# A change to a kernel

A Trainium2 kernel in Tile. Each change is traced through the code before it is run; then its result is given, and at the end why.

## The inputs

From the reference program:

~~~python
D_MODEL = 1024
BATCH = 1
SEQ = 256
DEPTH = 1
CHUNK = 64
D_CONV = D_MODEL
CONV_WIDTH = 31
D_SGU = D_MODEL
SGU_BLOCK = 128
SGU_GROUPS = 8
SGU_GROUP_DIM = D_SGU // SGU_GROUPS
D_IN = 2 * D_CONV + 2 * D_SGU + 2 * D_MODEL
SPLITS = (D_CONV, 2 * D_CONV, 2 * D_CONV + 2 * D_SGU, 2 * D_CONV + 2 * D_SGU + D_MODEL)
N_EXPERTS = 32
TOP_K = 4
D_EXPERT = D_MODEL
SWIGLU_LIMIT = 7.0
SWIGLU_ALPHA = 1.702
MOE_BLOCK = 128
LN_EPS = 1e-5
DEEPNORM_ALPHA = float((2 * DEPTH) ** 0.25)
DEEPNORM_BETA = float((8 * DEPTH) ** -0.25)
DEPTH_2 = 2
N_MIXERS = 2
N_POOL_LAYERS = (DEPTH_2 + 1) // 2
N_GDN_LAYERS = DEPTH_2 // 2
PLE_DIM = 256
D_FF = 4 * D_MODEL
POOL_WINDOWS = (2, 4, 8, 16)
N_POOL_GROUPS = len(POOL_WINDOWS)
POOL_GROUP = D_MODEL // N_POOL_GROUPS
GDN_HEADS = 8
GDN_HEAD_DIM = 128
GDN_KEY_DIM = GDN_HEADS * GDN_HEAD_DIM
GDN_VAL_DIM = GDN_HEADS * GDN_HEAD_DIM
GDN_CONV_DIM = 2 * GDN_KEY_DIM + GDN_VAL_DIM
CONV_WIDTH_2 = 4
RMS_EPS = 1e-6
L2_EPS = 1e-6
def setup_inputs(seed=0):
    out = dict(first_inputs(seed))
    for name, value in second_inputs(seed + 1).items():
        if name != "x":
            out[name + "_2"] = value
    return out
def setup_inputs(seed=0):
    import zlib
    import numpy as np
    out = dict(_drawn_inputs(seed))
    spreads = {}
    factors = {'b_mod': 4.473,
     'b_in': 8.0,
     'conv_b': 8.0,
     'ln_a_g': 8.0,
     'ln_a_b': 33.121,
     'b_a': 23.851,
     'ln_v_g': 8.0,
     'ln_v_b': 38.342,
     'b_s': 7.676,
     'b_b': 25.721,
     'b_out': 8.0,
     'b_router': 22.125,
     'b_gu': 8.0,
     'b_dn': 8.0,
     'post2_b': 3.048,
     'pool_b_2': 4.198,
     'gdn_norm_w_2': 25.824,
     'ple_gate_b_2': 8.0}
    for name, (base, spread) in spreads.items():
        noise = np.random.default_rng([zlib.crc32(name.encode()), seed]).standard_normal(out[name].shape)
        drawn = base * np.exp(spread * noise) if base else spread * noise
        out[name] = __import__('jax').numpy.asarray(drawn.astype(out[name].dtype))
    for name, factor in factors.items():
        out[name] = (out[name] * factor).astype(out[name].dtype)
    return out
~~~

## The kernel

This version passes the check below. Parts that the changes do not touch are left out, as marked.

~~~python
from contextlib import ExitStack, nullcontext
from itertools import chain, cycle
import concourse.bass as bass
import concourse.tile as tile
from concourse import mybir
from concourse.bass import ds
from concourse._compat import with_exitstack
F32 = mybir.dt.float32
F32R = mybir.dt.float32r
I32 = mybir.dt.int32
U32 = mybir.dt.uint32
AF = mybir.ActivationFunctionType
OP = mybir.AluOpType
AX = mybir.AxisListType
PSUM = bass.MemoryType.PSUM
T = 256
D = 1024
KT = 8
# ... lines 19 to 21 left out
N_ALL = 31
# ... lines 23 to 33 left out
NO = 3
# ... lines 35 to 40 left out
def dram(ap, offset, steps):
    return bass.AP(tensor=ap.tensor, offset=ap.offset + offset, ap=steps)
def fin(g):
    for _ in g:
        pass
class K:
    def __init__(self, tc, ins, out, ctx, dbg=None):
# ... lines 48 to 51 left out
        self.wp = ctx.enter_context(tc.tile_pool(name="wp", bufs=6))
        self.s8p = ctx.enter_context(tc.tile_pool(name="s8p", bufs=7))
        self.ps = ctx.enter_context(tc.tile_pool(name="ps", bufs=1, space=PSUM))
# ... lines 55 to 59 left out
        return self.ps.tile(shape, F32, name=self.uid("pb"), tag="bank", bufs=4)
    def dbank(self, shape):
        return self.ps.tile(shape, F32, name=self.uid("pd"), tag="pgu", bufs=4)
    def t(self, pool, shape, dt=F32, tag=None, bufs=None):
        n = self.uid(tag or "t")
        kw = {}
        if bufs is not None:
            kw["bufs"] = bufs
        return pool.tile(shape, dt, name=n, tag=tag or n, **kw)
    def s8(self, shape, dt=F32):
        return self.s8p.tile(shape, dt, name=self.uid("a8"), tag="s8")
    def s4(self, shape, dt=F32):
        return self.s4p.tile(shape, dt, name=self.uid("a4"), tag="s4")
    def s2(self, shape, dt=F32):
        return self.s2p.tile(shape, dt, name=self.uid("a2"), tag="s2")
    def split2(self, src, shape):
        nc = self.nc
        h, l = self.s2(shape, F32R), self.s2(shape, F32R)
        self.copied = nc.scalar.copy(h, src).ins
        self.halved = nc.vector.tensor_tensor(l, src, h.bitcast(F32), op=OP.subtract).ins
        return h, l
# ... lines 81 to 127 left out
    def split(self, pool, src, shape, tag, bufs=1, eng="a"):
# ... lines 129 to 149 left out
    def fm_steps(self, ps, wh, wl, xh, xl, n=2):
# ... lines 151 to 157 left out
    def dense_fm(self, ap, base, C, c0, xh, xl, ahead=None):
        w = self.wload(ap, base, C, 0, KT, c0, 256) if ahead is None else None
        ps = self.dbank([128, 2, T])
        for f in range(2):
            ws = self.wsplit(w[:, :, f * 128:f * 128 + 128]) if ahead is None else ahead[f]
# ... lines 163 to 166 left out
        for (tt, h), acc in accs.items():
# ... lines 168 to 174 left out
    def dense_tm(self, ap, base, C, c0, xh, xl, bias=None, c0b=0, bank=None, late=False):
# ... lines 176 to 182 left out
        for kc in range(0, KT, 4):
            w = self.wload(ap, base, C, kc * 128, 4, c0, 512)
            for a in range(0, 4, 2):
                ws = self.wsplit(w[:, a:a + 2])
# ... lines 187 to 237 left out
        ps = self.bank([128, 512])
# ... lines 239 to 265 left out
    def _phase_a(self, st, keep):
        nc, tc, i = self.nc, self.tc, self.i
        pa = self.pa = st.enter_context(tc.tile_pool(name="pa", bufs=1))
        self.hl = st.enter_context(tc.tile_pool(name="hla", bufs=3))
# ... lines 270 to 276 left out
        for tt in range(TT):
# ... lines 278 to 296 left out
        for tt in range(TT):
# ... lines 298 to 300 left out
        hh = self.s8([128, KT, T], F32R)
# ... lines 302 to 309 left out
        W = 6 * D
# ... lines 311 to 326 left out
        for j in range(4):
            pg, pv = self.dbank([128, 2, T]), self.dbank([128, 2, T])
# ... lines 329 to 361 left out
        for tt in range(TT):
# ... lines 363 to 368 left out
        ws = self.s4([128, 8, 128], F32)
# ... lines 370 to 420 left out
        for o, c0 in ((gb, 5), (ga, 4)):
            for j in range(4):
                p = self.dense_fm(i["w_in"], 0, W, c0 * D + j * 256, hh, hl)
                for f in range(2):
                    k = 2 * j + f
                    gate = nc.scalar.activation(o[:, k], p[:, f], AF.Sigmoid,
                                                bias=b_in[:, c0 * 8 + k:c0 * 8 + k + 1]).ins
# ... lines 428 to 440 left out
        for tt in range(TT):
# ... lines 442 to 448 left out
        for tt, pss in enumerate(rows):
# ... lines 450 to 454 left out
        ah = self.s8([128, KT, T], F32R)
        al = self.s8([128, KT, T], F32R)
# ... lines 457 to 492 left out
        keep.update(x1=x1, h2h=h2h, h2l=h2l)
# ... lines 494 to 500 left out
        s2 = []
        for tt in range(TT):
# ... lines 503 to 510 left out
        for tt in range(TT):
# ... lines 512 to 532 left out
        for tt in range(TT):
# ... lines 534 to 538 left out
    def route_consts(self):
        nc, i, c, E = self.nc, self.i, self.const, 32
        N = E
# ... lines 542 to 548 left out
        for cap in (128, 64, 32):
# ... lines 550 to 558 left out
        self.lg = self.t(c, [128, TT, E], F32, "lg")
# ... lines 560 to 568 left out
    def top4(self, pl, tt):
        nc, sm, N = self.nc, self.sm, 32
        br = self.rt[1]
        lg, W, M = self.lg[:, tt], self.W[:, tt], self.M[:, tt]
        nc.vector.tensor_tensor(lg, pl, br, op=OP.add)
# ... lines 574 to 588 left out
        nc.scalar.activation(ex, m8[:, 0:4], AF.Exp, bias=nm, accum_out=es)
# ... lines 590 to 594 left out
    def route(self, pb, p1, first):
        nc, sm = self.nc, self.sm
        E = N = 32
        wr, br, iota1, pcol = self.rt
        lg, W, M = self.lg, self.W, self.M
        iotaE = self.iotaE
        self.show("lg", lg)
        self.show("Wt", W)
        for tt in range(TT):
            pp = self.bank([128, N])
            if tt:
                nc.tensor.matmul(pp, self.ones, M[:, 0], start=True, stop=False)
            nc.tensor.matmul(pp, self.upper, M[:, tt], start=tt == 0, stop=True)
            nc.vector.scalar_tensor_tensor(p1[:, tt], pp, 1.0, M[:, tt], op0=OP.add, op1=OP.mult)
        pc = self.bank([N, E + 32])
        for tt in range(TT):
            nc.tensor.matmul(pc[:, :E], self.ones[:, :N], M[:, tt, :E], start=tt == 0, stop=tt == 1)
        for tt in range(TT):
# ... lines 613 to 615 left out
        nc.vector.scalar_tensor_tensor(key, pc[:, :E], 32.0, iotaE[:N, :E], op0=OP.mult, op1=OP.subtract)
# ... lines 617 to 620 left out
        nc.vector.scalar_tensor_tensor(kc, cc, 32.0, pcol, op0=OP.mult, op1=OP.subtract)
# ... lines 622 to 626 left out
        PP = self.t(pb, [N, 2, E], F32, "PP")
# ... lines 628 to 632 left out
        fin(first)
        pT = self.t(pb, [N, 2, T], F32, "pTr")
        tab = self.t(pb, [128, 4, TT, E], F32, "tab")
        def permute(z, pos, less=None):
            pr = self.bank([128, 2, TT, E])
            for tt in range(TT):
                for q in range(2):
                    x = pT[:, 1] if q else pos
# ... lines 641 to 645 left out
        def by_rank():
# ... lines 647 to 650 left out
            nc.vector.tensor_copy(pT, ptp)
            permute(0, pT[:, 0])
        def leftovers():
# ... lines 654 to 676 left out
            pos = self.s4([N, T])
            nc.vector.tensor_scalar(pos, pT[:, 0], base, None, op0=OP.subtract)
            less = self.s4([N, 128])
# ... lines 680 to 686 left out
        return pT, PP, eid, tab, by_rank, leftovers
    def onehot(self, oh, ow, pos, wt, r, cap, tts=range(TT)):
        nc = self.nc
        for tt in tts:
            nc.vector.tensor_scalar(oh[:, tt], self.iotas[128][:, :cap], pos[:, tt, r:r + 1], None, op0=OP.is_equal)
            nc.vector.tensor_scalar(ow[:, tt], self.iotas[128 if cap == 96 else cap], pos[:, tt, r:r + 1], wt[:, tt, r:r + 1],
# ... lines 693 to 703 left out
    def gathered(self, o, ps, k):
        self.nc.scalar.activation(o, ps, AF.Identity, bias=self.mod[:, 24 + k:25 + k], scale=self.mod[:, 32 + k:33 + k])
    def ex_gu(self, x, e, xe, off, cap):
        nc = self.nc
        n = cap // 32
        x["pg"] = pg = [self.ps.tile([128, 512], F32, name=self.uid("pgu"), tag="pgu", bufs=4) for _ in range(n)]
        for k in range(KT):
# ... lines 711 to 720 left out
            if k == 4 and x.get("n"):
                self.mid = ld.ins
            if k == 6 and x.get("n") == 0:
                x["dn"] = [self.dn_load(self.s8([128, 2, D]), e, 0)]
            if k == 7 and x.get("n") == 0:
                half = [self.dn_half(e, 6), self.dn_half(e, 7)]
                x["dn"] += [self.dn_load(self.s8([128, 2, D]), e, c) for c in (1, 2)] + [half]
                self.mid = self.ld
            for q in range(n if cap == 96 else 1):
                for c in range(4):
                    sl = slice(off, off + cap)
                    if n == 4:
                        o = pg[c]
                    elif n == 2:
                        o = pg[c % 2][64 * (c // 2):64 * (c // 2) + 64]
                    else:
                        o, sl = pg[q][32 * c:32 * c + 32], slice(off + 32 * q, off + 32 * q + 32)
                    nc.tensor.matmul(o, xe[:, k, sl], w[c], start=k == 0, stop=k == KT - 1, skip_group_check=True)
            yield
    def ex_evict(self, x, cap):
        pg = x["pg"]
        n = len(pg)
        x["gs"] = gs = self.s8([128, n * 512]) if n > 2 else self.s4([128, n * 512])
        for c in range(n):
            self.nc.scalar.copy(gs[:, c * 512:c * 512 + 512], pg[c])
    def ex_act(self, x, cap, bg):
        nc, pb, gs = self.nc, self.pb, x["gs"]
        x["act"] = act = self.s4([128, KT, cap])
        nb = len(x["pg"])
        for b in range(nb):
            pt = self.bank([128, 512])
            if cap == 128:
                for f in range(2):
                    for a in range(2):
                        nc.tensor.transpose(pt[:, (2 * f + a) * 128:(2 * f + a) * 128 + 128],
                                            gs[:, a * D + (2 * b + f) * 128:a * D + (2 * b + f) * 128 + 128], self.ident)
            else:
                for f in range(4):
                    nc.tensor.transpose(pt[:, f * 128:f * 128 + 128], gs[:, (4 * b + f) * 128:(4 * b + f) * 128 + 128],
                                        self.ident)
            quads = cap in (32, 96)
            if quads:
                sh = [128, 2, 4, 32]
                p = pt.rearrange("p (q a g c) -> p a g q c", q=4, a=2, g=2)
                bias = lambda a: bg[:, 8 * a:8 * a + 8].rearrange("p (g q) -> p g q", g=2)[:, :, :, None].to_broadcast(sh)
                av = act.rearrange("p (g q) c -> p g q c", g=2)[:, :, :, 32 * b:32 * b + 32]
            else:
                nf = 256 // cap
                sh = [128, nf, cap]
                p = pt.rearrange("p (f a c) -> p a f c", f=nf, a=2)
                bias = lambda a: bg[:, 8 * a + nf * b:8 * a + nf * b + nf, None].to_broadcast(sh)
                av = act[:, nf * b:nf * b + nf]
            g = self.t(pb, sh, F32, "eg", bufs=2)
            u = self.t(pb, sh, F32, "eu", bufs=2)
            s = self.t(pb, sh, F32, "esg", bufs=2)
            flat = lambda t: t.rearrange("p a b c -> p (a b c)" if quads else "p a b -> p (a b)")
            nc.vector.tensor_tensor(g, p[:, 0], bias(0), op=OP.add)
            nc.vector.tensor_tensor(u, p[:, 1], bias(1), op=OP.add)
            nc.vector.tensor_scalar(flat(g), flat(g), 7.0, None, op0=OP.min)
            nc.scalar.activation(flat(s), flat(g), AF.Sigmoid, scale=1.702)
            nc.vector.tensor_scalar(flat(u), flat(u), 7.0, -7.0, op0=OP.min, op1=OP.max)
            nc.vector.scalar_tensor_tensor(flat(u), flat(u), 1.0, flat(g), op0=OP.add, op1=OP.mult)
            nc.vector.tensor_tensor(av, u, s, op=OP.mult)
            yield
    def dn_load(self, w, e, c):
        self.ld = self.nc.sync.dma_start(w, self.i["w_dn"][0, ds(e, 1), c * 256:c * 256 + 256, :]
                               .rearrange("o (a p) f -> p (o a) f", p=128)).ins
        return [w[:, a] for a in range(2)]
    def dn_half(self, e, k):
        w = self.s4([128, D])
        self.nc.sync.dma_start(w, self.i["w_dn"][0, ds(e, 1), k * 128:k * 128 + 128, :].rearrange("o p f -> (o p) f"))
        return w
    def ex_down(self, x, e, cap):
        nc, act = self.nc, x["act"]
        x["pd"] = pd = [self.bank([128, 512]) for _ in range(2 if cap > 64 else 1)]
        for c in range(4):
            w = x["dn"].pop(0) if x.get("dn") else self.dn_load(self.t(next(self.wpools), [128, 2, D], F32, "w"), e, c)
            for a in range(2):
                k = 2 * c + a
                for h in range(2):
                    if cap > 64:
                        o, first, last = pd[h][:cap], k == 0, k == KT - 1
                    elif cap == 64:
                        o, first, last = pd[0][64 * h:64 * h + 64], k == 0, k == KT - 1
                    else:
                        j = 2 * h + a
                        o, first, last = pd[0][32 * j:32 * j + 32], c == 0, c == 3
                    nc.tensor.matmul(o, act[:, k], w[a][:, h * 512:h * 512 + 512], start=first, stop=last,
                                     skip_group_check=True)
            yield
    def ex_scatter(self, x, cap, ow):
        nc, pd = self.nc, x["pd"]
        y = self.s4([128, len(pd) * 512])
        for h, p in enumerate(pd):
            s5 = slice(h * 512, h * 512 + 512)
            rows = slice(0, max(cap, 96) if cap > 64 else 128)
            nc.vector.tensor_tensor(y[rows, s5], p[rows], self.g2[rows, s5] if cap > 64 else self.g2p, op=OP.mult)
        st = self.bank([128, T])
        for tt in range(TT):
            nc.tensor.transpose(st[:, tt * 128:tt * 128 + 128], ow[:, tt], self.ident)
        S = self.t(self.pb, [128, T], F32, "S", bufs=2)
        nc.scalar.copy(S, st)
        yield
        for tt in range(TT):
            for h in range(2):
                po = self.bank([128, 512])
                if cap > 64:
                    p, c0 = slice(0, cap), h * 512
                else:
                    p, c0 = slice(64 * h, 64 * h + 64), 0
                nc.tensor.matmul(po, S[p, tt * 128:tt * 128 + 128], y[p, c0:c0 + 512], start=True, stop=True)
                yt = self.ytok[:, tt, h * 512:h * 512 + 512]
                nc.vector.tensor_tensor(yt, po, yt, op=OP.add)
            yield
    def phase_b(self, keep):
        with ExitStack() as st:
            self.s4p = st.enter_context(self.tc.tile_pool(name="s4b", bufs=5))
            self._phase_b(st, keep)
    def _phase_b(self, st, keep):
        nc, tc, i = self.nc, self.tc, self.i
        E = 32
        pb = self.pb = st.enter_context(tc.tile_pool(name="pb", bufs=1))
        wx = st.enter_context(tc.tile_pool(name="wx", bufs=1))
        self.wpools = cycle([self.wp] * 6 + [wx])
        c4 = lambda: self.s4cp.tile([128, D], F32, name=self.uid("a4"), tag="s4")
        self.early = {(0, KT - 1): [c4, c4], (1, 0): [c4, lambda: self.t(self.pre, [128, D], F32, "lg")]}
        self.h2h, self.h2l = keep["h2h"], keep["h2l"]
# ... lines 848 to 855 left out
        for r, cap in order[1:]:
            if sum(c for _, c in cur) + cap > XC:
# ... lines 858 to 861 left out
        def fetch(u, pos, wt, nxt):
            if u == 1:
                for _ in range(FB):
# ... lines 865 to 869 left out
            for r, cap in units[u]:
                ow = self.t(pb, [128, TT, 128], F32, "ow", bufs=3)
                self.onehot(oh[:, :, off:off + cap], ow, pos, wt, r, cap)
                nxt.append((r, cap, xe, off, ow))
# ... lines 874 to 878 left out
        def first():
# ... lines 880 to 882 left out
            ow = self.t(pb, [128, TT, 128], F32, "ow", bufs=3)
            nxt.append((r, cap, xe, 0, ow))
            ps = [self.bank([128, 4, cap]) for _ in range(2)]
            for tt in range(TT):
                self.onehot(oh[:, :, :cap], ow, p1, self.W, 0, cap, [tt])
# ... lines 888 to 895 left out
        pT, PP, eid, tab, by_rank, leftovers = self.route(pb, p1, first())
        def weave(main, *fills, per=1):
            fills = list(fills)
            for _ in main:
                for _ in range(per):
                    while fills:
                        if next(fills[0], self) is not self:
                            break
                        fills.pop(0)
            for f in fills:
                for _ in f:
                    pass
        bgu = self.s8([E, 2 * D])
        nc.gpsimd.dma_start(bgu, i["b_gu"][0])
        bcol = self.t(pb, [128, 16, E], F32, "bcol")
        bdn = self.s4([E, D])
        nc.gpsimd.dma_start(bdn, i["b_dn"][0])
        ytok = self.ytok = keep["x1"]
        self.g2 = keep["g2"]
        self.g2p = self.t(pb, [128, 512], F32, "g2p")
        def biases():
# ... lines 917 to 921 left out
            nc.vector.tensor_copy(bcol, pbk)
            for h in range(2):
                nc.vector.tensor_copy(self.g2p[64 * h:64 * h + 64], self.g2[64 * h:64 * h + 64, h * 512:h * 512 + 512])
        def start():
            for tt in range(TT):
                for h in range(2):
                    po = self.bank([128, 512])
                    nc.tensor.matmul(po, pT[:E, 1, tt * 128:tt * 128 + 128], bdn[:, h * 512:h * 512 + 512],
# ... lines 930 to 938 left out
        pend, prev, old, left, pre = [start()] + [iter(())] * NO + [others()], None, None, N_ALL, self.pre_c(keep)
        late = []
        for u in range(len(units)):
            items = nxt
            for n, (r, cap, xe, off, ow) in enumerate(items):
                if 2 < left <= NPRE:
                    next(pre, None)
                left -= 1
# ... lines 947 to 950 left out
                x = {"n": N_ALL - 1 - left}
                fills = []
                if prev:
                    fills = [self.ex_act(prev[0], prev[2], prev[4])]
                    if old:
                        fills.insert(0, self.ex_scatter(old[0], old[2], old[3]))
                    else:
                        fills.insert(0, biases())
                    if pend:
                        fills.append(pend.pop(0))
                if n == 0 and u + 1 < len(units):
                    nxt = []
                    pend2 = fetch(u + 1, tab[:, 0], tab[:, 1], nxt)
                    if u:
                        next(pend2)
                    else:
                        fills, pend2 = [pend2], None
                else:
                    pend2 = None
                per = 2 if late else 1
                fills = late[:1] + fills + late[1:]
                late = []
                weave(self.ex_gu(x, e, xe, off, cap), *fills, per=per)
                self.ex_evict(x, cap)
# ... lines 975 to 987 stand in the diff
        self.ple_half(keep["ple_w"], 0)
        n = nc.values_load(self.n_over[0:1, 0:1], min_val=0, max_val=E - 1)
        with tc.For_i(0, n, 1):
            e = nc.sync.value_load(eid[0:1, 1, 0:1], min_val=0, max_val=E - 1)
            bst = self.s4([16, 128])
            nc.sync.dma_start(bst, i["b_gu"][0, ds(e, 1), :].rearrange("o (f p) -> (o f) p", p=128))
            pbt = self.bank([128, 16])
            nc.tensor.transpose(pbt, bst, self.ident[:16, :16])
            bc1 = self.t(pb, [128, 16], F32, "bc1")
            nc.vector.tensor_copy(bc1, pbt)
            oh = self.t(pb, [128, TT, XC], F32R, "oh", bufs=1)
            xe = self.t(pb, [128, KT, XC], F32, "xe", bufs=2)
            ow = self.t(pb, [128, TT, 128], F32, "ow", bufs=3)
            self.onehot(oh[:, :, :128], ow, tab[:, 2], tab[:, 3], 0, 128)
            fin(self.gather(xe, oh, 128))
            x = {}
            fin(self.ex_gu(x, e, xe, 0, 128))
            self.ex_evict(x, 128)
            fin(self.ex_act(x, 128, bc1))
            fin(self.ex_down(x, e, 128))
            fin(self.ex_scatter(x, 128, ow))
            t2 = self.s4([128, 2, TT, E])
# ... lines 1010 to 1015 left out
    def ln_row(self, x, rr, grow, eps=LN_EPS):
# ... lines 1017 to 1024 left out
        nc.vector.scalar_tensor_tensor(x, rr, mv[:, 0:1], grow, op0=OP.subtract, op1=OP.mult)
        nc.scalar.activation(x, x, AF.Copy, scale=r)
    def ln_sum(self, x, rr, sums, grow, brow, junk=None, c=None, acc=None, out=None, behind=None):
# ... lines 1028 to 1033 left out
        self.squared = nc.scalar.activation(junk, rr, AF.Square, bias=nm, accum_out=ss).ins
        with self.after(behind):
            self.centred = nc.vector.scalar_tensor_tensor(c, rr, nm, grow, op0=OP.add, op1=OP.mult).ins
        r = self.rsqrt(ss, 1, LN_EPS, 1.0 / D)
        for s in [slice(0, D)] if out is None else [slice(0, 512), slice(512, D)]:
# ... lines 1039 to 1042 left out
            self.normed = nc.vector.scalar_tensor_tensor(x[:, s], c[:, s], r, brow[:, s], op0=OP.mult, op1=OP.add, **kw).ins
            if out is not None:
                out(s)
    def flip(self, x, tt, xh, xl):
        nc = self.nc
        sl = slice(tt * 128, tt * 128 + 128)
        for k in range(0, KT, 4):
            ps = self.bank([128, 4, 128])
            for a in range(4):
                self.flipped = nc.tensor.transpose(ps[:, a], x[:, tt, (k + a) * 128:(k + a + 1) * 128], self.ident).ins
            kk = slice(k, k + 4)
            nc.scalar.copy(xh[:, kk, sl], ps)
            nc.vector.tensor_tensor(xl[:, kk, sl], ps, xh[:, kk, sl].bitcast(F32), op=OP.subtract)
    def after(self, ins):
        return self.tc.issue_after(ins) if ins is not None else nullcontext()
    def ln_both(self, x, total, grow, brow, beside=None):
        xh, xl = self.s8([128, KT, T], F32R), self.s8([128, KT, T], F32R)
        self.centred = None
        for tt in range(TT):
# ... lines 1062 to 1069 left out
    def ple_load(self, l):
        p = self.s4([128, TT, 256])
        self.nc.gpsimd.dma_start(p, dram(self.i["p_2"], l * T * 256, [[256, 128], [256 * 128, TT], [1, 256]]))
# ... lines 1073 to 1075 left out
        ps = self.bank([128, 2, T])
# ... lines 1077 to 1080 left out
    def ple_proj(self, o, p, w):
# ... lines 1082 to 1088 left out
        for tt, s5, pb in accs:
            nc.scalar.copy(o[:, tt, s5], pb)
    def ple_half(self, w, k):
        self.nc.sync.dma_start(w, dram(self.i["ple_proj_2"], k * 128 * D, [[D, 128], [1, D]]))
    def ple_w(self, l):
        return self.wload(self.i["ple_proj_2"], l * 256 * D, D, 0, 2, 0, D)
    def mlp_ple(self, l, x, xh, xl, pp, first=None, hook=None):
        nc, i = self.nc, self.i
        gb = self.rowcast(i["ple_gate_b_2"][l:l + 1], D)
        def gate():
            for h in range(2):
                s5 = slice(h * 512, h * 512 + 512)
                pss = self.dense_tm(i["ple_gate_w_2"], l * D * D, D, h * 512, xh, xl, bank=self.dbank)
                for tt in range(TT):
                    sg = self.s2([128, 512])
                    nc.vector.tensor_tensor(sg, pss[tt], gb[:, s5], op=OP.add)
                    nc.scalar.activation(sg, sg, AF.Sigmoid)
                    nc.vector.tensor_tensor(pp[:, tt, s5], pp[:, tt, s5], sg, op=OP.mult)
                    nc.vector.scalar_tensor_tensor(pp[:, tt, s5], x[:, tt, s5], ALPHA2, pp[:, tt, s5],
# ... lines 1108 to 1111 left out
        def up(j):
            ps = self.dense_fm(i["mlp_w1_2"], l * D * F, F, j * 256, xh, xl, first if j == 0 else None)
            r = self.s2([128, 2, T])
            nc.scalar.activation(r, ps, AF.Relu)
            nc.vector.tensor_tensor(r, r, r, op=OP.mult)
            return self.split2(r, [128, 2, T])
        def down(j, hh, hl):
            w = self.wload(i["mlp_w2_2"], l * F * D, D, j * 256, 2, 0, D)
            ws = [self.wsplit(w[:, k:k + 1]) for k in range(2)]
            for part in (((0, 0), (0, 1), (1, 0), (1, 1)),) if j < NJ - 1 else (((0, 0), (0, 1)), ((1, 0), (1, 1))):
                for k in range(2):
                    self.mm_tm({p: accs[p] for p in part}, hh, hl, *ws[k], k, 1, j == 0 and k == 0,
                               j == NJ - 1 and k == 1)
        prev = up(0)
        for j in range(1, NJ):
            cur = up(j)
            down(j - 1, *prev)
            prev = cur
# ... lines 1130 to 1133 left out
        down(NJ - 1, *prev)
        def total(tt):
            sums = self.t(self.sm, [128, 2], F32, "lnq")
            for h in range(2):
                s5 = slice(h * 512, h * 512 + 512)
                nc.vector.scalar_tensor_tensor(pp[:, tt, s5], accs[tt, h], 1.0, pp[:, tt, s5], op0=OP.mult, op1=OP.add,
                                               accum_out=sums[:, h:h + 1])
            return sums
        return pp, total
    def pre_c(self, keep):
        nc, i = self.nc, self.i
        c4 = lambda: self.s4cp.tile([128, D], F32, name=self.uid("a4"), tag="s4")
        srcs = ("pool_scale_2", "post2_g", "ln_gain_2", "ln_bias_2")
        rows, pb = self.s4([4, D]), self.s4([1, D])
        for n, name in enumerate(srcs):
            nc.gpsimd.dma_start(rows[n:n + 1], dram(i[name], 0, [[D, 1], [1, D]]))
        psr, pg, bias, lg, lb = c4(), c4(), c4(), self.t(self.pre, [128, D], F32, "lg"), self.t(self.pre, [128, D], F32, "lb")
        nc.gpsimd.dma_start(bias[0:1], dram(i["pool_b_2"], 0, [[D, 1], [1, D]]))
        nc.gpsimd.dma_start(pb, dram(i["post2_b"], 0, [[D, 1], [1, D]]))
        for n, o in enumerate((psr, pg, lg, lb)):
            for h in range(2):
                s5 = slice(h * 512, h * 512 + 512)
                pt = self.bank([128, 512])
                nc.tensor.matmul(pt, self.ident[:4, n:n + 1].to_broadcast([4, 128]), rows[:, s5], start=True, stop=True)
                nc.scalar.copy(o[:, s5], pt)
        nc.vector.tensor_tensor(bias[0:1], bias[0:1], rows[0:1], op=OP.mult)
        nc.vector.scalar_tensor_tensor(bias[0:1], pb, ALPHA2, bias[0:1], op0=OP.mult, op1=OP.add)
        yield
        PT = self.s8([128, 4, 384])
        d = self.s4([128, 2, T], I32)
        nc.gpsimd.iota(d[:, 0], pattern=[[1, T]], base=0, channel_multiplier=-1)
        nc.gpsimd.iota(d[:, 1], pattern=[[1, T]], base=1, channel_multiplier=0)
        m = self.s4([128, 4, T])
        df, rc = m[:, 2], m[:, 3]
        nc.vector.tensor_copy(df, d[:, 0])
        for g in range(4):
            n = 2 << g
            own = PT[:, g, 256:384]
            nc.vector.tensor_scalar(m[:, 0], df, 0.0, None, op0=OP.is_ge)
            nc.vector.scalar_tensor_tensor(m[:, 1], df, float(n), m[:, 0], op0=OP.is_lt, op1=OP.mult)
            nc.vector.tensor_scalar(rc[:, :n], d[:, 1, :n], float(n), None, op0=OP.min)
            nc.vector.reciprocal(rc[:, :n], rc[:, :n])
            nc.vector.scalar_tensor_tensor(own, m[:, 1, :128], 1.0 / n, self.ident, op0=OP.mult, op1=OP.subtract)
            nc.vector.tensor_scalar(PT[:, g, 128:T], m[:, 1, 128:], 1.0 / n, None, op0=OP.mult)
            nc.vector.tensor_copy(PT[:, g, n:128], own[:, n:])
# ... lines 1179 to 1207 stand in the diff
            for a in range(4):
                c = 4 * h + a
                cs, g = slice(c * 128, c * 128 + 128), c // 2
                if tt == 0:
                    nc.tensor.matmul(pp[:, a], r[:, 0, cs], PT[:, g, :128], start=True, stop=True)
# ... lines 1213 to 1229 stand in the diff
        pp = self.s8([128, TT, D])
        ple = self.ple_proj(pp, keep["p0"], pw)
        next(ple)
        sums = [self.t(self.sm, [128, 2], F32, "lnq") for tt in range(TT)]
        s1, junk = self.t(self.sm, [128, 2], F32, "lnq"), self.t(self.s2p, [128, D], F32, "lnj", bufs=1)
        for h in range(2):
            s5 = slice(h * 512, h * 512 + 512)
            nc.scalar.activation(junk[:, s5], r[:, 1, s5], AF.Identity, accum_out=s1[:, h:h + 1])
        self.ln_row(r[:, 0], r[:, 0], keep["post2"])
        sp = [pooled(0, h) for h in range(2)]
# ... lines 1240 to 1250 stand in the diff
        self.ln_sum(rr[:, 1], rr[:, 1], sums[1], *keep["ln00"])
        self.flip(rr, 1, xh, xl)
        return rr, xh, xl, pp
    def gdn_small(self):
        nc, i, c = self.nc, self.i, self.const
        C = 4112
        sm = self.small = {n: self.t(c, s, F32, n) for n, s in
                           (("wba", [128, KT, 16]), ("dtb", [128, 8]), ("ea", [128, 8]), ("norm", [128, 1]))}
        nc.gpsimd.dma_start(sm["wba"], dram(i["gdn_w_in_2"], 4096, [[C, 128], [128 * C, KT], [1, 16]]))
        nc.gpsimd.dma_start(sm["dtb"], dram(i["gdn_dt_bias_2"], 0, [[0, 128], [1, 8]]))
        nc.gpsimd.dma_start(sm["ea"], dram(i["gdn_a_log_2"], 0, [[0, 128], [1, 8]]))
        nc.gpsimd.dma_start(sm["norm"], dram(i["gdn_norm_w_2"], 0, [[1, 128], [1, 1]]))
        for n in ("wbah", "wbal"):
            sm[n] = self.t(c, [128, KT, 16], F32R, n)
        nc.scalar.copy(sm["wbah"], sm["wba"])
        nc.vector.tensor_tensor(sm["wbal"], sm["wba"], sm["wbah"].bitcast(F32), op=OP.subtract)
        sm["conv"] = self.columns(c, None, "conv", [i["gdn_conv_2"].rearrange("o k (c p) -> (o k c) p", p=128)])
    def gdn_consts(self):
        nc, c, tmp = self.nc, self.const, lambda: self.s4([128, 128], I32)
        jp = tmp()
        nc.gpsimd.iota(jp, pattern=[[1, 128]], base=0, channel_multiplier=0)
# ... lines 1272 to 1288 left out
    def gdn_gates(self, pc, xh, xl, out):
        nc, i = self.nc, self.i
        H = 8
        wh, wl, dtb, ea = (self.small[n] for n in ("wbah", "wbal", "dtb", "ea"))
        pl = self.bank([16, T])
        for k in range(KT):
            nc.tensor.matmul(pl, wh[:, k], xh[:, k], start=k == 0, stop=False)
            nc.tensor.matmul(pl, wh[:, k], xl[:, k], start=False, stop=False)
            nc.tensor.matmul(pl, wl[:, k], xh[:, k], start=False, stop=k == KT - 1)
        lt = self.t(pc, [16, T], F32, "lt")
        nc.scalar.copy(lt, pl)
        yield
        pt = self.bank([128, TT, 16])
        for tt in range(TT):
# ... lines 1303 to 1310 left out
        nc.scalar.activation(ax, ax, AF.Ln, bias=1.0)
# ... lines 1312 to 1317 left out
        pg = self.bank([128, 3, 16])
        nc.tensor.matmul(pg[:, 0], self.uinc, gf, start=True, stop=True)
        for c in range(2):
            nc.tensor.matmul(pg[:, 1 + c], self.chs[:, c], gf, start=True, stop=True)
        S = lambda n: self.t(pc, [128, 16], F32, n)
        gc, eg, ed, be = S("gc"), S("geg"), S("ged"), S("gbe")
        nc.vector.tensor_copy(gc, pg[:, 0])
# ... lines 1325 to 1327 left out
        for c in range(2):
            p = slice(64 * c, 64 * c + 64)
            nc.vector.tensor_tensor(ed[p], pg[p, 1 + c], gc[p], op=OP.subtract)
        nc.scalar.activation(ed, ed, AF.Exp)
        gl = self.t(pc, [128, 2, 16], F32, "ggl")
        nc.scalar.activation(gl, pg[:, 1:3], AF.Exp)
        nc.vector.tensor_tensor(be, beta, eg, op=OP.mult)
        DT, DTB = self.s8([128, 16, 128]), self.s8([128, 16, 128])
# ... lines 1336 to 1341 left out
        out.update(beta=beta, eg=eg, ed=ed, be=be, gl=gl, DT=DT, DTB=DTB)
        for q in range(4):
# ... lines 1344 to 1350 left out
            for j in range(4):
                nc.scalar.activation(d[:, j], pt[:, j], AF.Exp, bias=ngc[:, 4 * q + j:4 * q + j + 1])
            nc.vector.tensor_tensor(DTB[:, 4 * q:4 * q + 4], d, rowb(beta, 4 * q), op=OP.mult)
        yield
    def gdn_ops(self, J, bank):
        nc = self.nc
        sh = [128, J, 128]
        def flip(o, a):
# ... lines 1359 to 1361 left out
            if o is not None:
                nc.scalar.copy(o, pt)
# ... lines 1364 to 1369 left out
        def put(WQ, pt, w):
            for c in range(2):
                o = 64 * (c if w else 1 - c)
                nc.scalar.copy(WQ[:, :, c, o:o + 64], pt[:, :, 64 * c:64 * c + 64])
# ... lines 1374 to 1383 left out
    def gdn_front(self, qr, st, pg, xh, xl, conv, gt, feed, more=()):
# ... lines 1385 to 1388 left out
        tl = lambda n, bufs: self.t(pg, sh, F32, "g_" + n, bufs=bufs)
        def proj(which):
            ps = self.dbank([128, 2, T])
            y = self.t(pg, [128, 2, T], F32, "g_y", bufs=2)
# ... lines 1393 to 1409 left out
        def l2n(o, pt):
            scaled(o, pt, self.rsqrt(sumsq(pg, pt, "f"), J, 1e-6, tag="f"))
# ... lines 1412 to 1422 left out
        scaled(q, pt, self.rsqrt(sumsq(pg, pt, "f"), J, 1e-6 * 128.0, 128.0, tag="f"))
# ... lines 1424 to 1427 left out
        nc.vector.tensor_tensor(kb, k, bc(gt["be"]), op=OP.mult)
# ... lines 1429 to 1441 left out
        WQ = st["WQ"] = self.s4([128, J, 2, 128])
        put(WQ, flip(None, q), False)
        yield
    def gdn_back(self, hd, st, pg, o, gl):
# ... lines 1446 to 1449 left out
        tl = lambda n: self.t(pg, sh, F32, "g_" + n, bufs=2)
# ... lines 1451 to 1454 left out
        nc.vector.tensor_tensor(Tm, idb, flip(None, E), op=OP.subtract)
        nc.vector.tensor_tensor(U, idb, E, op=OP.subtract)
        nc.vector.tensor_tensor(E, AT, lm(1), op=OP.mult)
        yield
        for n in range(1, 6):
            nc.scalar.copy(P, pairs(E, Tm))
# ... lines 1461 to 1463 left out
            nc.vector.tensor_tensor(U, U, pairs(P, U), op=OP.subtract)
# ... lines 1465 to 1470 left out
        nc.scalar.copy(u, pairs(U, v))
        yield
        S = None
        for n in range(4):
# ... lines 1475 to 1477 left out
            if n:
                nc.tensor.matmul(p1, WQ[:, tt, c], S, start=True, stop=False, skip_group_check=True)
                vn = self.t(pg, [128, 128], F32, "g_vn", bufs=4)
                nc.vector.tensor_tensor(vn[vr], u[vr, tt], p1[vr], op=OP.subtract)
# ... lines 1482 to 1487 left out
            self.back_pe = nc.tensor.matmul(p1[orow], qk[vr, tt, vr], vn[vr], start=n == 0, stop=True,
                                            skip_group_check=True).ins
            if n < 3:
                S2 = self.t(pg, [128, 128], F32, "g_S", bufs=4)
# ... lines 1492 to 1494 left out
                else:
                    nc.scalar.copy(S2, p3)
                S = S2
            nc.scalar.copy(o[orow, tt], p1[orow])
            yield
        scaled(o, o, self.rsqrt(sumsq(pg, o, "b"), TT, 1e-6, 1.0 / 128))
# ... lines 1501 to 1503 left out
    def _gdn_layer(self, est, x, xh, xl, conv, normw, first):
        nc, tc, i = self.nc, self.tc, self.i
        pg = est.enter_context(self.tc.tile_pool(name="pg", bufs=1))
# ... lines 1507 to 1521 left out
        os = self.s8([128, 16, 128])
        zs = self.s8([128, KT, T])
# ... lines 1524 to 1528 left out
        def gated(h):
# ... lines 1530 to 1536 left out
            nc.scalar.copy(oh[:, h], zs[:, h])
            nc.vector.tensor_tensor(ol[:, h], zs[:, h], oh[:, h].bitcast(F32), op=OP.subtract)
        sts = [{} for _ in range(4)]
        front = lambda q, *more: self.gdn_front(q, sts[q], pg, xh, xl, conv, gt, feed, *more)
        def back(q):
            hs = [self.gdn_back(h, sts[q], pg, os[:, TT * h:TT * h + TT], gt["gl"]) for h in (2 * q, 2 * q + 1)]
# ... lines 1543 to 1548 left out
        def drive(main, nm, fill, nf, skip=0):
            acc, live = 0, True
            for n, _ in enumerate(main):
# ... lines 1552 to 1555 left out
            for _ in fill:
# ... lines 1557 to 1561 left out
        def out(k0):
            w = self.wload(i["gdn_w_out_2"], 0, D, k0 * 128, 2, 0, D)
            ws = [self.wsplit(w[:, k:k + 1]) for k in range(2)]
            for part in [[(t, h)] for t in range(TT) for h in range(2)] if k0 < 6 else [[(t, 0), (t, 1)] for t in range(TT)]:
                for k in range(2):
                    self.mm_tm({p: accs[p] for p in part}, oh, ol, *ws[k], k0 + k, 1, k0 + k == 0, k0 + k == 7)
                yield
        fin = lambda *gs: [None for g in gs for _ in g]
        f = front(0, zproj(0))
        for n, _ in enumerate(self.gdn_gates(pg, xh, xl, gt)):
            for _ in range(GS[n]):
                next(f)
        for _ in range(FE):
# ... lines 1575 to 1578 left out
        oh = self.s8([128, KT, T], F32R)
        ol = self.s8([128, KT, T], F32R)
        fin(heads(range(6)))
        accs = {}
        def last():
            accs.update({(tt, h): self.dbank([128, 512]) for tt in range(TT) for h in range(2)})
            for k0 in (0, 2):
                yield from out(k0)
            for _ in range(NP):
# ... lines 1588 to 1590 left out
        with tc.issue_after(self.back_pe):
            fin(rest)
        fin(heads((6, 7)), out(6))
        rr = self.s8([128, TT, D])
# ... lines 1595 to 1604 left out
    def phase_c0(self, keep):
        nc = self.nc
        self.s4p = self.s4cp
        with self.tc.tile_pool(name="hlc", bufs=3) as self.hl, self.tc.tile_pool(name="s2a", bufs=10) as self.s2p:
            x, xh, xl, pp = self.pool_layer(keep["x1"], keep)
# ... lines 1610 to 1612 left out
            ahead = keep["ahead"] = []
            rr, total = self.mlp_ple(0, x, xh, xl, pp, hook=lambda: ahead.extend(
# ... lines 1615 to 1617 left out
            keep["x"] = self.ln_both(rr, total, *self.lnrow(0, 1))
            self.show("xb0", keep["x"][0])
    def phase_c1(self, keep):
        with ExitStack() as st:
            self.s4p = self.s4cp
            self._phase_c1(st, keep["ahead"], *keep["x"])
    def _phase_c1(self, st, ahead, x, xh, xl):
        nc, tc, i = self.nc, self.tc, self.i
        self.hl = st.enter_context(tc.tile_pool(name="hld", bufs=3))
        rr, total = self.gdn_layer(x, xh, xl, self.small["conv"], self.small["norm"], ahead)
        with tc.tile_pool(name="s2b", bufs=12) as self.s2p:
            p, w = self.ple_load(1), self.ple_w(1)
            pp, hl, ws = self.s8([128, TT, D]), [], []
            def beside(tt):
                if tt == 0:
                    hl.extend(self.split2(self.ple_in(p), [128, 2, T]))
                    ws.extend(self.wsplit(w[:, k:k + 1]) for k in range(2))
                accs = {(tt, h): self.dbank([128, 512]) for h in range(2)}
                for k in range(2):
                    self.mm_tm(accs, *hl, *ws[k], k, 1, k == 0, k == 1)
# ... lines 1638 to 1651 left out
def first_and_second_block_kernel(ctx, tc, ins, out):
    k = K(tc, ins, out, ctx)
    keep = {}
    k.phase_a(keep)
    k.s4cp = ctx.enter_context(tc.tile_pool(name="s4c", bufs=3))
    with tc.tile_pool(name="pre", bufs=1) as k.pre:
# ... lines 1658 to 1665 left out
def kernel(**inputs):
# ... lines 1667 to 1670 left out
    arrays, ins = {}, {}
    for name in _INS:
        a = np.ascontiguousarray(inputs[name])
        arrays[f"in_{name}_dram"] = a
        ins[name] = nc.dram_tensor(f"in_{name}_dram", a.shape, mybir.dt.from_np(a.dtype), kind="ExternalInput").ap()
# ... lines 1676 to 1680 left out
~~~

## The check

Each version is built for the chip and then run in the instruction-level simulator with its race detector on. The run must end, and the outputs must be finite and agree with the reference within bounds. A version can fail by a data race, a semaphore race, a deadlock, NaN or inf, wrong values, a read of memory that it has not written, or a refusal by the build. The simulator fills memory that was never written with NaN and refuses most reads of bytes that still belong to an earlier tile. Tile gives a tile its slot at its first write; tiles of one tag take their slots in the order in which the code first writes them, while other ready work may be reordered; a deadlock over slots is found when the kernel is built.

## Change 1, to the kernel above

~~~diff
--- before.py
+++ after.py
@@ -975,13 +975,11 @@
                 if prev and not old:
                     late = [self.ex_down(prev[0], prev[1], prev[2])] + ([pend2] if pend2 else [])
                 elif prev:
-                    weave(self.ex_down(prev[0], prev[1], prev[2]), *([pend2] if pend2 else []))
+                    weave(self.ex_down(prev[0], prev[1], prev[2]),
+                          *([pend2] if pend2 else [] if left else [self.ex_act(x, cap, bcol[:, :, r])]))
                 old, prev = prev, (x, e, cap, ow, bcol[:, :, r])
-        if old:
-            fin(self.ex_scatter(old[0], old[2], old[3]))
-        x, e, cap, ow, bg = prev
-        fin(self.ex_act(x, cap, bg))
-        fin(self.ex_down(x, e, cap))
+        x, e, cap, ow, _ = prev
+        weave(self.ex_down(x, e, cap), self.ex_scatter(old[0], old[2], old[3]))
         fin(self.ex_scatter(x, cap, ow))
         fin(pre)
         keep["ple_w"] = self.t(self.pre, [128, D], F32, "plew")
@@ -1179,29 +1177,23 @@
             nc.vector.tensor_tensor(PT[:, g, :n], m[:, 1, :n], rc[:, :n], op=OP.mult)
             nc.vector.tensor_tensor(PT[:, g, :n], PT[:, g, :n], self.ident[:, :n], op=OP.subtract)
         yield
-        ws = [self.s4([128, 4, 256]) for h in range(2)]
-        for h in range(2):
-            nc.sync.dma_start(ws[h], dram(i["pool_w_2"], h * 4 * 256 * 128, [[256, 128], [256 * 128, 4], [1, 256]]))
+        w = self.s8([128, KT, 256])
+        nc.sync.dma_start(w, dram(i["pool_w_2"], 0, [[256, 128], [256 * 128, KT], [1, 256]]))
         p = self.s4([128, TT, 256])
         nc.sync.dma_start(p, dram(i["p_2"], 0, [[256, 128], [256 * 128, TT], [1, 256]]))
-        wh, wl = self.s8([128, KT, 256], F32R), self.s8([128, KT, 256], F32R)
         for h in range(2):
-            w = ws[h]
-            w4 = w.rearrange("p (g k) d -> p g k d", k=2)
+            w4 = w[:, 4 * h:4 * h + 4].rearrange("p (g k) d -> p g k d", k=2)
             nc.vector.tensor_tensor(w4, w4, psr[:, h * 512:h * 512 + 512].rearrange("p (g d) -> p g d", g=2)[:, :, None, :]
                                     .to_broadcast([128, 2, 2, 256]), op=OP.mult)
-            hh = wh[:, 4 * h:4 * h + 4]
-            nc.scalar.copy(hh, w)
-            nc.vector.tensor_tensor(wl[:, 4 * h:4 * h + 4], w, hh.bitcast(F32), op=OP.subtract)
         pT = self.t(self.pre, [128, 2, T], F32, "pT")
         nc.scalar.copy(pT, self.ple_in(p))
-        keep.update(p0=pT, post2=pg, pool_b=bias, ln00=(lg, lb), pool_w=(wh, wl), PT=PT)
+        keep.update(p0=pT, post2=pg, pool_b=bias, ln00=(lg, lb), pool_w=w, PT=PT)
         yield
     def pool_layer(self, r, keep):
         nc, i = self.nc, self.i
         pw = keep["ple_w"], self.t(self.wp, [128, 2, D], F32, "w")[:, 0]
         self.ple_half(pw[1], 1)
-        (wh, wl), PT, bias = keep["pool_w"], keep["PT"], keep["pool_b"]
+        w, PT, bias = keep["pool_w"], keep["PT"], keep["pool_b"]
         rr, xh, xl = self.s8([128, TT, D]), self.s8([128, KT, T], F32R), self.s8([128, KT, T], F32R)
         def pooled(tt, h):
             pp = self.bank([128, 4, 128])
@@ -1213,17 +1205,20 @@
                 else:
                     nc.tensor.matmul(pp[:, a], r[:, 0, cs], PT[:, g, 128:T], start=True, stop=False)
                     nc.tensor.matmul(pp[:, a], r[:, 1, cs], PT[:, g, T:], start=False, stop=True)
-            return self.split2(pp, [128, 4, 128])
-        def mixed(tt, h, ah, al):
+            a = self.s2([128, 4, 128])
+            if h:
+                self.halved = nc.vector.tensor_copy(a, pp).ins
+            else:
+                self.copied = nc.scalar.copy(a, pp).ins
+            return a
+        def mixed(tt, h, av):
             ps = self.bank([128, 2, 256])
             for q in range(2):
                 g = 2 * h + q
                 nc.tensor.matmul(ps[:, q], self.ones[0:1], bias[0:1, g * 256:g * 256 + 256], start=True, stop=False)
                 for a in (2 * q, 2 * q + 1):
                     k = 4 * h + a
-                    nc.tensor.matmul(ps[:, q], ah[:, a], wh[:, k], start=False, stop=False)
-                    nc.tensor.matmul(ps[:, q], al[:, a], wh[:, k], start=False, stop=False)
-                    nc.tensor.matmul(ps[:, q], ah[:, a], wl[:, k], start=False, stop=a == 2 * q + 1)
+                    nc.tensor.matmul(ps[:, q], av[:, a], w[:, k], start=False, stop=a == 2 * q + 1)
             s5 = slice(h * 512, h * 512 + 512)
             nc.vector.scalar_tensor_tensor(rr[:, tt, s5], r[:, tt, s5], ALPHA2, ps.rearrange("p a b -> p (a b)"),
                                            op0=OP.mult, op1=OP.add, accum_out=sums[tt][:, h:h + 1])
@@ -1240,11 +1235,11 @@
         self.ln_sum(r[:, 1], r[:, 1], s1, keep["post2"], None, behind=self.normed)
         self.lo_after, self.hi_after = self.halved, self.copied
         for h in range(2):
-            mixed(0, h, *sp[h])
+            mixed(0, h, sp[h])
         sp = [pooled(1, h) for h in range(2)]
         self.ln_sum(rr[:, 0], rr[:, 0], sums[0], *keep["ln00"])
         for h in range(2):
-            mixed(1, h, *sp[h])
+            mixed(1, h, sp[h])
         self.flip(rr, 0, xh, xl)
         with self.after(self.flipped):
             fin(ple)
~~~

### Trace

1. The diff, hunk by hunk.
- Hunk 1: on the last item (`left` is 0, no `pend2`) `ex_act(x)` is woven into `ex_down(prev)`; after the loop `ex_down(x)` is woven with `ex_scatter(old)`. Touches PSUM tag `bank` (`bufs=4`), `s4b` (5 slots), `s8p` (7 slots), weight tiles.
- Hunk 2: `pool_w_2` goes into one `s8` tile `w` [128, 8, 256], scaled in place; two `s4` tiles and the `wh`, `wl` split go.
- Hunk 3: `pooled` copies `pp` into one fp32 `s2` tile, VectorE for h=1, ScalarE for h=0; `mixed` issues one fp32 matmul per k.
- Hunk 4: call sites pass `sp[h]`.

2. Is the new `ex_act` reached once, on the right item? `left = N_ALL` = 31 and `left -= 1` runs per item. `x["n"] = N_ALL - 1 - left` is 0 on the first item and 30 when `left` is 0, so 31 items fit the constant. `pend2` needs `u + 1 < len(units)`, so it is None in the last unit. `order` and `units` are left out. The call follows `ex_evict(x, cap)`, so `x["gs"]` and `x["pg"]` exist, and `bcol[:, :, r]` is the value formerly stored as `bg`.

3. Which caps meet here? The lines that set them are left out; `route_consts` lists 128, 64, 32 and the code also handles 96. `ex_down` takes 2 banks for cap > 64, otherwise 1. Both cases are traced.

4. Bank order in the first new weave, call prev P and last item L. `weave` steps the main generator, then one fill step. With caps of 32 or 64:
- down c=0 writes `pd_P`, then act b=0 writes `pt`; L has `cap // 32` = 1 or 2 such tiles.
- each `pt` is freed by the two `tensor_tensor` reads `p[:, 0]`, `p[:, 1]`, which need the transposes, `bcol` and slots of tags `eg` and `eu` (step 9).
- live banks: `pd_P` plus at most one or two `pt`, 3 of 4 at most.
With cap 128 on both: `pd_P` holds 2, and four `pt` pass through the other 2; a `pt` is released with nothing later in code order needed. No cycle forms.

5. Bank order in the second weave. Small caps: c=0 writes `pd_L`; scatter step 1 reads `pd_P` into `y` and writes `st`. Live: `pd_P`, `pd_L`, `st` = 3. Then `pd_P` frees, `st` frees at `nc.scalar.copy(S, st)`, and `po` tiles come two per step, each freed by the add into `yt`. Largest case: `pd_P` 2 and `pd_L` 2 fill all 4, since c=0 writes h=0 and h=1. `st` must wait for a slot. The `y` multiply reads `pd_P`, whose matmuls all stand earlier, and is written before `st`. So `pd_P` frees without `st`, provided `y` gets its `s4` slot; step 6 tests that.

6. Does `s4b` with 5 slots hold? Live candidates at the first weave: `act_P` (read by `ex_down(P)`), `gs_L` (`s4` when n ≤ 2), new `act_L`: 3. At the second weave `act_P` and `gs_L` are free; `act_L` and `y_P` are live: 2, then `y_L`. In the passing loop, `ex_gu` runs with `y_old`, `gs_prev`, `act_prev` in turn, and `gs_x` is first written while `act_prev` is unread: 2 to 3 live. The new peak is 3, beside whatever `pre_c` holds. `pre_c` stage 3 formerly held `ws[0]`, `ws[1]`, `p`; now only `p`. All are read within their stage. `bdn` is consumed by `start()`; `others()` is left out. If `act_L` had to wait, `act_P` frees when `ex_down(P)` finishes; its matmuls need no output of `ex_act(L)`, but the `pt` transposes interleave on TensorE and need only banks. With 3 of 5 slots the wait does not arise on the printed lines.

7. Is `old` the right item after the loop? `old, prev = prev, (x, ...)` makes `old` = P, whose `ex_down` ran in the last trip, so `pd` is set. The item before P was scattered inside L's `ex_gu` fills. `ow` has `bufs=3`: P's `ow` is now read after L's `ex_act` and first down step, but no further `ow` is written until the `For_i` body, which follows both scatters. The dropped `if old` guard is harmless with 31 items. `ytok` additions keep the order P then L.

8. Weight slots: `ex_down` loads `w` tiles from `self.wpools` in code order, each read by its own c step. Those matmuls need `act_L`, complete after the first weave, whose tail loop drains the fill. Closed by `for f in fills: for _ in f`.

9. Tags `eg`, `eu`, `esg` (`bufs=2`): `ex_act(P)` was drained in L's `ex_gu` weave before `ex_act(L)` begins, so their order is unchanged.

10. Hunk 2 load. Old half h: offset h·4·256·128, step 256·128, count 4, so k = 4h + a starts at k·32768. New: offset 0, the same step, count 8. Identical elements. Size 8·256·4 = 8 KiB per partition, the same as an `s8([128, KT, T])` tile. The DMA is fp32 to fp32 on `nc.sync`, no cast. `w[:, 4h:4h+4]` splits into g=2, k=2; `psr` columns h·512 + g·256 scale group 2h + g, as before. Kept `s8` tiles drop from `wh`, `wl` to `w`, so pressure falls by one. The slot is now first written by a DMA; Tile adds that wait, and tag order follows the code.

11. Hunk 3 operands. `av[:, a]` is [128, 128] fp32 stationary, `w[:, k]` [128, 256] fp32 moving, both SBUF; `ex_down` and the `PT` matmuls print the same dtype pair, and both dtypes match here. `r` rows and `pp` are fully written: four a slices of 128 columns, then one whole-tile copy, with one PSUM input. `a` as a tile name is bound after the loop over `a` ends. `sp[h]` is now one tile, matching `mixed(tt, h, av)`.

12. Accumulation. For q=0: bias matmul `start=True` on columns 0..255, a=0 adds, a=1 adds and stops. q=1 starts afterwards. The Trainium skill, page PSUM — Partial Sum Buffer, states that a first matmul clears the written-bits of the bank but not its data; q=0 is complete by then, so its sum stays. Full fp32 products replace the three-term split, which omitted only low·low; the value differs by rounding.

13. `self.halved`, `self.copied`: `[pooled(0, h) for h in range(2)]` sets `copied` at h=0 and `halved` at h=1 before `lo_after, hi_after` read them, on VectorE and ScalarE as before. These feed order-only edges to earlier instructions; their users are left out. The two copies read different live tiles, hence different banks.

14. Weighing. No certain fault appears. Values, shapes and indices hold. The riskiest new access is `st` and `po` in the final weave while `pd_P` and `pd_L` both hold banks; the `y` multiply, written before `st`, frees `pd_P` and closes it. The remaining risk is a slot deadlock through left-out lines. The forecast is a pass.

Verdict before the run: it passes the check (chance of passing: 82 in 100).

### Result

The version passed the check. It also gave the right result on a Trainium2 chip.

## Why change 1 passed

A near version deadlocked:

~~~text
DeadlockException: Deadlock detected!
Tile w1701_8772 (needed by I-8686, BassTileLoopBlock from kernel.py::988) is waiting for a slot of tag 'w' of pool 'wp' (bufs=6); only 1 of that tag's slots is held (by w1678_8657), but this control-flow block can't start until as many are free as its body uses.
Tile a42066_10939 (needed by I-10940, InstDMACopy from kernel.py::122) is waiting for a slot of tag 's4' of pool 's4c' (bufs=3); all of that tag's slots are held by a41499_7832, a41500_7833, a41806_9164.
If the tiles on a line above must be live at the same time, raise bufs= for their tag or give some of them another tag.
  line 1672, in kernel: with tile.TileContext(nc) as tc:
~~~

From that version to this one:

~~~diff
--- before.py
+++ after.py
@@ -1178,5 +1178,5 @@
             nc.vector.tensor_tensor(PT[:, g, :n], PT[:, g, :n], self.ident[:, :n], op=OP.subtract)
         yield
-        w = self.t(self.wp, [128, KT, 256], F32, "w")
+        w = self.s8([128, KT, 256])
         nc.sync.dma_start(w, dram(i["pool_w_2"], 0, [[256, 128], [256 * 128, KT], [1, 256]]))
         p = self.s4([128, TT, 256])
~~~

The exposed place is the pool weight `w`. `pre_c` loads it, `fin(pre)` completes that before `with tc.For_i(0, n, 1)`, and its last readers are the `mixed` matmuls in `pool_layer`, after the loop. So it holds a slot across the whole loop.

The deciding rule comes from the near version's message: a control-flow block cannot start until as many slots of a tag are free as its body still needs.

The near version wrote `self.t(self.wp, [128, KT, 256], F32, "w")`. One of the 6 slots was held (`w1678_8657`; the two versions differ only in this tile's line), and the 5 free ones were too few for the body, whose `ex_down` takes its weights from `self.wpools`. The slot frees only after the loop, so the wait is circular. The `s4c` line is likely a consequence: two of its holders (`a41499_7832`, `a41500_7833`) have consecutive numbers and fit two of the `c4` tiles of `pre_c`, which stand in the passing kernel too, and the third, `a41806_9164`, is numbered after the loop body's `w1701_8772`; in the passing kernel the loop starts and their later readers run.

`w = self.s8([128, KT, 256])` keeps it right. The tile lives in `s8p` (`bufs=7`), where the original kernel carried `wh` and `wl` over the same loop. One 8 KiB tile replaces two, and tag `w` stays free. Likewise `pool_layer` takes its `wp` tile for `pw[1]` only after the loop.

The trace in hindsight. Step 10 decided it: "Kept `s8` tiles drop from `wh`, `wl` to `w`", two to one. It did not mention that `w` stays live across `For_i`, nor the block's slot rule, and step 14 ranked `st` and `po` as riskiest, while the near version broke on the weight's tag. Step 2 (31 items, `units`), step 3 (caps), step 6 (`others()`) and step 13 (users of `lo_after`, `hi_after`) rested on left-out lines. The pass settles step 14's doubt about a slot deadlock and shows the fp32 matmul within bounds; the chip run agreed. Whether the case of both caps above 64 in step 5 was run cannot be told, since the caps are not printed.

To carry over. When a change moves a tile to another pool tag, find its first write and last read; if a `For_i` block lies between them, check that the tiles held across the block leave free the slots of that tag that the body still needs.
